# A change to a kernel

A Trainium2 kernel in raw Bass. Each change is traced through the code before it is run; then its result is given, and at the end why.

## The inputs

From the reference program:

~~~python
D_MODEL = 1024
BATCH = 1
SEQ = 512
DEPTH = 2
MLSTM_HEADS = 4
MLSTM_QK_DIM = 64
MLSTM_V_DIM = 128
MLSTM_QK_W = MLSTM_HEADS * MLSTM_QK_DIM
MLSTM_W = MLSTM_HEADS * MLSTM_V_DIM
MLSTM_CHUNK = 128
QK_CONV = 4
FORGET_BIAS = 3.0
ATTN_HEADS = 8
ATTN_KV_HEADS = 2
ATTN_HEAD_DIM = 64
ATTN_W = ATTN_HEADS * ATTN_HEAD_DIM
ATTN_KV_W = ATTN_KV_HEADS * ATTN_HEAD_DIM
WINDOW = 128
ROPE_THETA = 10000.0
MIX_W = MLSTM_W + ATTN_W
SPLITS = (MLSTM_QK_W, MLSTM_QK_W, MLSTM_W, MLSTM_W, 2 * MLSTM_HEADS, ATTN_W, ATTN_KV_W, ATTN_KV_W)
IN_W = sum(SPLITS)
D_FF = 2816
FFN_CONV = 3
EPS = 1e-6
GRID_W = 64
CTX_LEN = 256
D_MIX = D_MODEL
HEAD_DIM = 64
POOL_GROUPS = 4
POOL_WINDOWS = (2, 4, 8, 16)
POOL_DIM = D_MIX // 4
POOL_GROUP_DIM = POOL_DIM // POOL_GROUPS
NA_HEADS = (D_MIX - POOL_DIM) // 2 // HEAD_DIM
NA_DIM = NA_HEADS * HEAD_DIM
NA_KH = 8
NA_KW = 16
RET_HEADS = (D_MIX - POOL_DIM - NA_DIM) // HEAD_DIM
RET_DIM = RET_HEADS * HEAD_DIM
RET_CHUNK = 128
CONV_W = 3
def setup_inputs(seed=0):
    out = dict(first_inputs(seed))
    for name, value in second_inputs(seed + 1).items():
        if name != "x":
            out[name + "_2"] = value
    return out
def setup_inputs(seed=0):
    import zlib
    import numpy as np
    out = dict(_drawn_inputs(seed))
    spreads = {}
    factors = {'attn_sinks': 2.714,
     'b_mod_2': 3.808,
     'norm1_g_2': 8.0,
     'pool_scale_2': 8.0,
     'na_rpb_2': 31.717,
     'ret_decay_fwd_2': 3.651,
     'ret_decay_bwd_2': 3.618,
     'ret_gn_g_2': 8.0,
     'norm2_g_2': 8.0,
     'conv_b_2': 8.0,
     'final_g_2': 8.083}
    for name, (base, spread) in spreads.items():
        noise = np.random.default_rng([zlib.crc32(name.encode()), seed]).standard_normal(out[name].shape)
        drawn = base * np.exp(spread * noise) if base else spread * noise
        out[name] = __import__('jax').numpy.asarray(drawn.astype(out[name].dtype))
    for name, factor in factors.items():
        out[name] = (out[name] * factor).astype(out[name].dtype)
    return out
~~~

## The kernel

This version passes the check below. Parts that the changes do not touch are left out, as marked.

~~~python
from contextlib import ExitStack
import numpy as np
import concourse.bass as bass
from concourse import mybir
F32 = mybir.dt.float32
F32R = mybir.dt.float32r
ALU = mybir.AluOpType
ACT = mybir.ActivationFunctionType
AX = mybir.AxisListType
P = 128
D = 1024
DC = D // P
SEQ = 512
CTX = 256
TOK = SEQ + CTX
DEPTH = 2
EPS = 1e-6
FF = 2816
HALF = FF // P // 2
# ... lines 20 to 25 left out
NA_H = 6
RET_H = 6
# ... lines 28 to 48 left out
        self.sem = ctx.enter_context(nc.semaphore(name))
        self.base = 0
        self.n = 0
    def at(self, n):
        return n + self.base
# ... lines 54 to 56 left out
def later(n):
    return not isinstance(n, int) or n > 0
# ... lines 59 to 68 left out
def at(i, n=1):
    return slice(i, i + n) if isinstance(i, int) else bass.ds(i, n)
def build(nc, a, out):
    ctx = ExitStack()
    with ctx:
        base = (nc.sbuf_base + 31) // 32 * 32
        used = [base]
        def sb(name, shape, dt=F32, offset=None):
            size = 4 * int(np.prod(shape[1:]))
            if offset is None:
                offset = used[0]
                used[0] += (size + 31) // 32 * 32
            return nc.alloc_sbuf_tensor_at(name, shape, dt, offset=offset)
# ... lines 82 to 85 left out
        X = sb("X", [P, DC, TOK])
        o_h = used[0]
        HH = sb("HH", [P, DC, TOK], F32R)
        HL = sb("HL", [P, DC, TOK], F32R)
        o_big = room(N2 * TOK * 4)
        o_stage = used[0]
        STAGE = [sb(f"STAGE{s}", [P, HALF * P]) for s in range(2)]
        WH = [sb(f"WH{s}", [P, HALF * P], F32R) for s in range(2)]
        WL = [sb(f"WL{s}", [P, HALF * P], F32R) for s in range(2)]
        o_tmp = room(5 * TOK * 4)
        SQ = [sb(f"SQ{s}", [P, TOK], offset=o_tmp + s * TOK * 4) for s in range(2)]
        RSTD = sb("RSTD", [P, TOK], offset=o_tmp + 3 * TOK * 4)
        CG = sb("CG", [P, TOK], offset=o_tmp)
        CV = sb("CV", [P, TOK], offset=o_tmp + TOK * 4)
        T1 = [sb(f"T1{s}", [P, TOK], offset=o_tmp + s * TOK * 4) for s in range(2)]
        VEC1 = [sb(f"VEC1_{l}", [P, V1_N]) for l in range(DEPTH)]
        VEC2 = [sb(f"VEC2_{l}", [P, V2_N]) for l in range(DEPTH)]
        FIN = sb("FIN", [P, DC])
        CST1 = sb("CST1", [P, C1_N])
        CS = sb("CS", [P, C_SMALL])
        IDENT, BLK, RROT = CS[:, 0:128], CS[:, 128:256], CS[:, 256:384]
        MODBUF = [sb(f"MODBUF{i}", [P, DC, P], offset=o_stage + i * HALF * P * 4) for i in range(6)]
        ONES = sb("ONES", [P, P])
        EPSC = sb("EPSC", [P, 1])
        ZERO = sb("ZERO", [P, 1])
        MEAN = sb("MEAN", [P, P])
        MODS = [sb(f"MOD{l}", [P, 48, 2]) for l in range(DEPTH)]
        A1S = [sb(f"A1_{l}", [P, DC, 2]) for l in range(DEPTH)]
        A2S = [sb(f"A2_{l}", [P, DC, 2]) for l in range(DEPTH)]
# ... lines 115 to 120 stand in the diff
        GH = sb("GH", [P, HALF, TOK], F32R, offset=o_big)
        GL = sb("GL", [P, HALF, TOK], F32R, offset=o_big + HALF * TOK * 4)
        GH1 = sb("GH1", [P, HALF, SEQ], F32R, offset=o_big)
        GL1 = sb("GL1", [P, HALF, SEQ], F32R, offset=o_big + HALF * SEQ * 4)
        Y = sb("Y", [P, DC, SEQ], offset=o_big + 2 * HALF * SEQ * 4)
        PS = [ctx.enter_context(nc.psum_tensor(f"PS{i}", [P, 1024], F32)) for i in range(4)]
        sig = {}
        def S(name):
            if name not in sig:
                sig[name] = Signal(nc, ctx, name)
            return sig[name]
        def block():
            return nc.Block(no_gpsimd_drain=True)
        def done(**counts):
            for name, n in counts.items():
                S(name).base += n
                S(name).n = 0
        def load(pairs):
            loaded = S("small_loaded")
            with block() as b:
                @b.sync
                def _(sp):
                    for dst, src in pairs:
                        sp.dma_start(dst, src).then_inc(loaded.sem, 16)
                    sp.wait_ge(loaded.sem, loaded.at(16 * len(pairs)))
# ... lines 146 to 161 left out
        loaded = [S("w_loaded0"), S("w_loaded1")]
        w_hi, w_lo, acc_done, acc_free = S("w_hi"), S("w_lo"), S("acc_done"), S("acc_free")
        own_done, tap_done, silu_done = S("own_done"), S("tap_done"), S("silu_done")
        gated, g_hi, g_lo = S("gated"), S("g_hi"), S("g_lo")
        sq_done, sq_summed, log_done, rstd_done = S("sq_done"), S("sq_summed"), S("log_done"), S("rstd_done")
        t_done, h_hi, h_lo, added = S("t_done"), S("h_hi"), S("h_lo"), S("added")
        def stream_sync(sp, segments):
            for seg, g, _ in place(segments):
                def body(t, s):
                    if later(t + g - 1):
# ... lines 172 to 175 left out
        def split_high(act, g, s, size):
            act.wait_ge(loaded[s].sem, loaded[s].at((g - s) * 8 + 16))
            act.activation(WH[s][:, 0:size], STAGE[s][:, 0:size], ACT.Copy).then_inc(w_hi.sem, 1)
# ... lines 179 to 189 left out
        def stream_act(act, segments):
            for seg, g, after in place(segments):
                tokens, j0 = seg.tokens, seg.half * HALF
                def rows(t, s):
# ... lines 194 to 197 left out
                    if seg.squares:
                        act.wait_ge(acc_free.sem, acc_free.at(t + g + 1))
                        if later(t - 1):
                            act.wait_ge(sq_summed.sem, sq_summed.at(t - 1))
                        act.activation(SQ[s][:, 0:tokens], seg.squares(t), ACT.Square).then_inc(sq_done.sem, 1)
                def hidden(t, s, j):
                    buf = (CG, CV)[s]
                    act.wait_ge(acc_done.sem, acc_done.at(t + g + 1))
                    if later(j + j0):
# ... lines 207 to 212 left out
                    if s == 1:
# ... lines 214 to 216 left out
                        act.activation(seg.gh[:, at(j), 0:tokens].rearrange("p a t -> p (a t)"),
                                       CV[:, 0:tokens], ACT.Copy).then_inc(g_hi.sem, 1)
# ... lines 219 to 267 left out
        def stream_pe(pe, segments):
            for seg, g, _ in place(segments):
# ... lines 270 to 276 left out
                def body(t, s):
                    pe.wait_ge(w_lo.sem, w_lo.at(t + g + 1))
                    if later(t + g - 1):
# ... lines 280 to 290 left out
                    if seg.squares and later(t):
# ... lines 292 to 308 left out
        def normed_stream(segments, tokens, scale, shift, fresh=False, gain=None):
# ... lines 310 to 315 left out
            with block() as b:
                @b.sync
                def _(sp):
                    stream_sync(sp, segments)
# ... lines 320 to 346 left out
                def _(dve):
                    if gain:
                        dve.wait_ge(rstd_done.sem, rstd_done.at(1))
                        y_scaled = S("y_scaled")
# ... lines 351 to 400 left out
        def update_x(gain):
            y_scaled = S("y_scaled")
            with block() as b:
                @b.scalar
                def _(act):
                    rstd_act(act, 1, SEQ, 0)
                @b.vector
                def _(dve):
                    dve.wait_ge(rstd_done.sem, rstd_done.at(1))
                    for c in range(DC + 1):
                        if c < DC:
                            dve.scalar_tensor_tensor(out=Y[:, c, :], in0=Y[:, c, :], scalar=gain(c),
                                                     in1=RSTD[:, 0:SEQ], op0=ALU.mult,
                                                     op1=ALU.mult).then_inc(y_scaled.sem, 1)
                        if c:
                            dve.wait_ge(y_scaled.sem, y_scaled.at(c))
                            dve.tensor_tensor(X[:, c - 1, 0:SEQ], X[:, c - 1, 0:SEQ], Y[:, c - 1, :],
                                              ALU.add).then_inc(added.sem, 1)
            done(log_done=1, rstd_done=1, y_scaled=DC, added=DC)
        def split_stream(src, chunks, tokens, segments):
            first = segments[0]
            first.ready = (h_lo, 0)
            with block() as b:
                @b.sync
                def _(sp):
                    stream_sync(sp, segments)
                @b.scalar
                def _(act):
                    for c, z in enumerate(chunks):
                        act.activation(HH[:, c, 0:tokens], src[:, z, 0:tokens], ACT.Copy).then_inc(h_hi.sem, 1)
                    split_high(act, 0, 0, first.size)
                    split_high(act, 1, 1, first.size)
                    stream_act(act, segments)
                @b.vector
                def _(dve):
                    for c, z in enumerate(chunks):
                        dve.wait_ge(h_hi.sem, h_hi.at(c + 1))
                        dve.tensor_tensor(HL[:, c, 0:tokens], src[:, z, 0:tokens],
                                          HH[:, c, 0:tokens].bitcast(F32), ALU.subtract).then_inc(h_lo.sem, 1)
                    split_low(dve, 0, 0, first.size)
                    split_low(dve, 1, 1, first.size)
                    stream_dve(dve, segments)
                @b.tensor
                def _(pe):
                    stream_pe(pe, segments)
            done(**stream_counts(segments), h_hi=DC, h_lo=DC)
        def region(offset, size):
            at_, end = [offset], offset + size
            def take(name, shape):
# ... lines 450 to 452 left out
                return sb(name, shape, offset=o)
# ... lines 454 to 465 left out
        PW = [b1(f"PW{i}", [P, 4, PAIR]) for i in range(2)]
        PTT = [b1(f"PTT{i}", [P, 2 * SEQ]) for i in range(2)]
# ... lines 468 to 479 stand in the diff
                if later(t - RING + 1):
# ... lines 481 to 494 stand in the diff
            VEC, MOD = VEC2[l], MODS[l]
            mod_sum = S("mod_sum")
            with block() as b:
                @b.vector
                def _(dve):
                    mod_add(dve, l, MLSTM_TILES.start, MOD_N, MOD_LATE).then_inc(mod_sum.sem, 1)
                    dve.wait_ge(mod_sum.sem, mod_sum.at(1))
                    for dst, scale, gain in ((A1S[l], 1, V2_N1), (A2S[l], 4, V2_N2)):
                        dve.scalar_tensor_tensor(
                            out=dst[:], in0=MOD[:, scale * DC:(scale + 1) * DC, :], scalar=1.0,
                            in1=VEC[:, gain:gain + DC].unsqueeze(2).broadcast_to([P, DC, 2]),
                            op0=ALU.add, op1=ALU.mult)
            done(mod_sum=1)
        def mix1_prepare(VEC, l):
            vt_ps, vt_free, rot_ps, rot_free = S("vt_ps"), S("vt_free"), S("rot_ps"), S("rot_free")
            own_done, conv_done = S("own_done"), S("conv_done")
            rope = [AQ1, AQ1 + 1, AQ1 + 2, AQ1 + 3, AK1]
            with block() as b:
                @b.sync
                def _(sp):
                    mod_sync(sp, l, PREPARE_TILES)
                @b.tensor
                def _(pe):
                    pe.matmul(PS[3][0:4, 0:SEQ], CST1[:, C1_SELF:C1_SELF + 4], Z1[:, GT1, :],
                              start=True, stop=True)
                    for i in range(4):
                        if later(i - 1):
                            pe.wait_ge(vt_free.sem, vt_free.at(i - 1))
                        for c in range(4):
                            ins = pe.transpose(PS[i % 2][:, c * P:c * P + P],
                                               Z1[:, V1 + c, i * P:i * P + P], IDENT)
                        ins.then_inc(vt_ps.sem, 1)
                    for i in range(4):
# ... lines 528 to 541 stand in the diff
                        act.wait_ge(vt_ps.sem, vt_ps.at(i + 1))
                        act.activation(VT[:, i, :], PS[i % 2][:, 0:SEQ], ACT.Copy).then_inc(vt_free.sem, 1)
                    for c in range(4):
# ... lines 545 to 548 left out
                    act.activation(AVT[:].rearrange("p a b -> p (a b)"), PS[2][:, 0:SEQ],
                                   ACT.Copy).then_inc(vt_free.sem, 1)
                    act.activation(Z1[:, O1:O1 + 4, :], Z1[:, O1:O1 + 4, :], ACT.Sigmoid)
# ... lines 552 to 557 stand in the diff
                    for c in range(4):
                        dve.wait_ge(own_done.sem, own_done.at(c + 1))
                        for k in range(3):
# ... lines 561 to 577 left out
        def mix1_gates(VEC, l):
            abs_done, exp_done, ln_done, scans, gt_ps = (S("abs_done"), S("exp_done"), S("ln_done"),
                                                         S("scan_step"), S("gt_ps"))
            with block() as b:
                @b.vector
                def _(dve):
                    scan_step = S("scan_step")
# ... lines 585 to 601 left out
                    dve.scalar_tensor_tensor(out=NM[0:4, :], in0=CUM[0:4, :], scalar=-1.0,
                                             in1=MX[0:4, :], op0=ALU.mult, op1=ALU.subtract).then_inc(scan_step.sem, 1)
# ... lines 604 to 610 stand in the diff
                    mod_sync(sp, l, GATE_TILES)
                @b.scalar
                def _(act):
                    act.wait_ge(scans.sem, scans.at(1))
                    act.activation(AB[0:4, :], XF[0:4, :], ACT.Abs).then_inc(abs_done.sem, 1)
                    act.wait_ge(abs_done.sem, abs_done.at(1))
# ... lines 617 to 633 stand in the diff
                     "hsq_done", "hms_ps", "hln_done", "hrstd", "head_out")
            bc_ps, em_done, w_exp, w_done, s_ps, p_done, pv_done, den_step, hsq, hms, hln, hrstd, head_out = (
# ... lines 636 to 643 stand in the diff
                    mod_sync(sp, l, MLSTM_TILES)
                @b.tensor
                def _(pe):
                    def rows(h):
                        sel = CST1[0:4, C1_SELH + h * P:C1_SELH + (h + 1) * P]
                        if later(h):
                            pe.wait_ge(w_exp.sem, w_exp.at(NB * h))
# ... lines 651 to 654 left out
                    def scores(n):
                        h, i = divmod(n, NB)
                        r, q = 64 * (h % 2), (i % 2) * SEQ
                        if later(n - 1):
# ... lines 659 to 664 left out
                    rows(0)
                    scores(0)
# ... lines 667 to 674 stand in the diff
                        if i == 0 and later(h):
                            pe.wait_ge(den_step.sem, den_step.at(4 * h))
                        w = PT[i % 2][:, 0:SEQ - i * P]
                        pe.matmul(PS[2][:, i * P:SEQ], VT[:, i, h * P:h * P + P], w,
                                  start=(i == 0), stop=(i == NB - 1))
                        pe.matmul(PS[2][:, SEQ + i * P:], ONES[:], w,
                                  start=(i == 0), stop=(i == NB - 1)).then_inc(pv_done.sem, 1)
                        if i == 1 and h > 0:
# ... lines 683 to 690 stand in the diff
                    def weights(h, i):
                        n = NB * h + i
                        if later(n - 1):
                            act.wait_ge(p_done.sem, p_done.at(n - 1))
                        act.activation(WT[i % 2][:, 0:SEQ - i * P], PS[0][:, i * P:SEQ], ACT.Exp,
                                       scale=-1.0, bias=GT[:, 4 * i + h:4 * i + h + 1]).then_inc(w_exp.sem, 1)
# ... lines 697 to 702 stand in the diff
                        act.activation(RSTD[:, 0:SEQ], PS[3][:, 0:SEQ], ACT.Ln, scale=float(D // P),
                                       bias=EPSC[:, 0:1]).then_inc(hln.sem, 1)
                        act.wait_ge(hln.sem, hln.at(h + 1))
                        act.activation(RSTD[:, 0:SEQ], RSTD[:, 0:SEQ], ACT.Exp, scale=-0.5).then_inc(hrstd.sem, 1)
                    for h in range(4):
# ... lines 708 to 710 left out
                        act.activation(EM[h % 2][:], PS[0][:, SEQ:], ACT.Exp).then_inc(em_done.sem, 1)
                        weights(h, 0)
# ... lines 713 to 718 stand in the diff
                @b.gpsimd
                def _(pool):
                    for n in range(N):
                        pool.wait_ge(w_exp.sem, w_exp.at(n + 1))
                        pool.affine_select(out=WT[n % 2][:, 0:P], in_=WT[n % 2][:, 0:P],
                                           compare_op=ALU.is_ge, fill=0.0, base=0, pattern=[[1, P]],
                                           channel_multiplier=-1).then_inc(w_done.sem, 1)
                @b.vector
                def _(dve):
                    def weigh(h, i):
                        n, q = NB * h + i, (i % 2) * SEQ
                        dve.wait_ge(s_ps.sem, s_ps.at(n + 1))
                        dve.wait_ge(w_done.sem, w_done.at(n + 1))
                        if later(n - 1):
                            dve.wait_ge(pv_done.sem, pv_done.at(n - 1))
# ... lines 734 to 736 left out
                    def divide(h):
                        dve.wait_ge(pv_done.sem, pv_done.at(NB * (h + 1)))
                        dve.wait_ge(em_done.sem, em_done.at(h + 1))
                        if later(h):
# ... lines 741 to 769 left out
            done(bc_ps=4, em_done=4, w_exp=16, w_done=16, s_ps=16, p_done=16, pv_done=16, den_step=16,
                 hsq_done=4, hms_ps=4, hln_done=4, hrstd=4, head_out=8)
        HSQ, DEN = SQ[0][:, 0:SEQ], SQ[1][:, 0:SEQ]
        def window_attention(VEC, l):
            names = ("s_ps", "masked", "max_step", "exp_done", "sink_exp", "norm_step", "pt_ps",
                     "pt_done", "pv_done", "o_done")
            s_ps, masked, max_step, exp_done, sink_exp, norm_step, pt_ps, pt_done, pv_done, o_done = (
                S(n) for n in names)
            units = [(n, kv) for n in range(4) for kv in range(2)]
            U = len(units)
# ... lines 780 to 782 left out
            with block() as b:
                @b.sync
                def _(sp):
                    mod_sync(sp, l, WINDOW_TILES)
                @b.tensor
                def _(pe):
                    def scores(u):
                        n, kv = units[u]
                        r = 64 * kv
                        if later(u - 1):
# ... lines 793 to 800 left out
                    def mixed(u):
# ... lines 802 to 804 left out
                        pe.wait_ge(pt_done.sem, pt_done.at(u + 1))
                        if later(u):
                            pe.wait_ge(o_done.sem, o_done.at(u))
# ... lines 808 to 811 left out
                        ins.then_inc(pv_done.sem, 1)
                    scores(0)
                    scores(1)
# ... lines 815 to 822 stand in the diff
                        blocks = (0, 1) if n else (1,)
                        for m in blocks:
                            for j in range(4):
                                ins = pe.transpose(PS[2][:, m * SEQ + j * P:m * SEQ + j * P + P],
                                                   PW[u % 2][:, j, m * P:m * P + P], IDENT)
# ... lines 828 to 833 stand in the diff
                    def turned(u):
                        act.wait_ge(pt_ps.sem, pt_ps.at(u + 1))
                        if later(u - 1):
                            act.wait_ge(pv_done.sem, pv_done.at(u - 1))
                        b0 = 0 if units[u][0] else SEQ
                        act.activation(PTT[u % 2][:, b0:], PS[2][:, b0:], ACT.Copy).then_inc(pt_done.sem, 1)
                    for u, (n, kv) in enumerate(units):
# ... lines 841 to 845 left out
                                                 accum_out=SUMS[u % 2][:, j:j + 1])
                        ins.then_inc(exp_done.sem, 1)
# ... lines 848 to 853 stand in the diff
                    max_step, norm_step = S("max_step"), S("norm_step")
                    def masked_max(u):
# ... lines 856 to 859 left out
                        if later(u - 1):
# ... lines 861 to 875 left out
                    def store_rows(u):
                        n, kv = units[u]
                        r = 64 * kv
                        dve.wait_ge(pv_done.sem, pv_done.at(u + 1))
                        dve.tensor_copy(Z1[r:r + 64, AQ1:AQ1 + 4, n * P:n * P + P],
                                        PS[3][r:r + 64, 0:SEQ].rearrange("p (j q) -> p j q", j=4)
                                        ).then_inc(o_done.sem, 1)
                    masked_max(0)
                    for u, (n, kv) in enumerate(units):
                        lo = 0 if n else P
                        if u + 1 < U:
# ... lines 887 to 896 left out
                        dve.wait_ge(norm_step.sem, norm_step.next())
                        if u:
# ... lines 899 to 905 stand in the diff
        PP = [h2(f"PP{i}", [P, 2, PADN]) for i in range(5)]
        INV = h2("INV", [P, 2, TOK])
        PU = h2("PU", [P, 2, TOK])
        PWM = h2("PWM", [P, 2, P])
        def pooling(tokens, VEC):
            pads, copied, psum, y_ps, o_done = (S("pads"), S("copied"), S("pool_step"), S("y_ps"), S("o_done"))
            rs = ranges(tokens)
            with block() as b:
                @b.gpsimd
                def _(pool):
                    pool.memset(PP[0][:], 0.0).then_inc(pads.sem, 1)
                @b.scalar
                def _(act):
                    act.wait_ge(pads.sem, pads.at(1))
                    act.activation(PP[0][:, :, PADX:PADX + SEQ], Z[:, PO:PO + 2, 0:SEQ], ACT.Copy)
                    if tokens == TOK:
                        act.activation(PP[0][:, :, PADC:PADC + CTX], Z[:, PO:PO + 2, SEQ:TOK], ACT.Copy)
                    act.activation(ZERO[:], ZERO[:], ACT.Copy).then_inc(copied.sem, 1)
                    act.wait_ge(y_ps.sem, y_ps.at(2))
                    for c in range(2):
                        for t0, tn in rs:
                            act.activation(Z[:, PO + c, t0:t0 + tn], PS[c][:, t0:t0 + tn], ACT.Copy,
                                           scale=VEC[:, V2_PS + c:V2_PS + c + 1])
                @b.vector
                def _(dve):
                    pool_step = S("pool_step")
# ... lines 932 to 953 left out
                def _(pe):
                    pe.wait_ge(psum.sem, psum.at(4 + 4 * len(rs) + 2))
                    for c in range(2):
                        for t0, tn in rs:
                            ins = pe.matmul(PS[c][:, t0:t0 + tn], PWM[:, c, :], PU[:, c, t0:t0 + tn],
                                            start=True, stop=True)
                        ins.then_inc(y_ps.sem, 1)
# ... lines 961 to 970 left out
        def neighborhood(bias, layer, tokens):
            vt_ps, vt_free, vg_done = S("vt_ps"), S("vt_free"), S("vg_done")
            VG = [SQ[i][:].rearrange("p (c r g) -> p c r g", c=3, r=8) for i in range(2)]
            with block() as b:
                @b.scalar
                def _(act):
                    def gather(k):
                        if later(2 * k - 2):
                            act.wait_ge(vt_ps.sem, vt_ps.at(2 * k - 2))
                        for c in range(3):
                            ins = act.activation(VG[k % 2][:, c], grid(Z[:, NV + c, 0:SEQ], (0, 8), COL0[k], SPAN),
                                                 ACT.Copy)
# ... lines 983 to 985 left out
                    for g in range(10):
                        act.wait_ge(vt_ps.sem, vt_ps.at(g + 1))
                        act.activation(VTN[:, g, :], PS[g % 2][:, 0:3 * P], ACT.Copy).then_inc(vt_free.sem, 1)
                        if g % 2 and g // 2 + 2 < 4:
                            gather(g // 2 + 2)
                    for c in range(3):
                        for k in range(4):
                            act.activation(QP[:, c, k * P:k * P + P].rearrange("p (r g) -> p r g", r=8),
                                           grid(Z[:, NQ + c, 0:SEQ], (0, 8), 16 * k, 16), ACT.Copy, scale=0.125)
                    if tokens == TOK:
                        act.activation(QP[:, :, SEQ:TOK], Z[:, NQ:NQ + 3, SEQ:TOK], ACT.Copy, scale=0.125)
                @b.tensor
                def _(pe):
                    for g in range(10):
                        if later(g - 1):
                            pe.wait_ge(vt_free.sem, vt_free.at(g - 1))
                        pe.wait_ge(vg_done.sem, vg_done.at(min(g // 2 + 1, 4)))
                        for c in range(3):
                            if g < 8:
                                src = SQ[g // 2 % 2][:, c * PAIR + (g % 2) * P:c * PAIR + (g % 2) * P + P]
                            else:
                                src = Z[:, NV + c, SEQ + (g - 8) * P:SEQ + (g - 7) * P]
                            ins = pe.transpose(PS[g % 2][:, c * P:c * P + P], src, IDENT)
                        ins.then_inc(vt_ps.sem, 1)
# ... lines 1010 to 1012 left out
            U = len(units)
            names = ("s_ps", "masked", "max_step", "exp_done", "norm_step", "pt_ps", "pt_done",
                     "pv_done", "o_done", "bias_done")
            s_ps, masked, max_step, exp_done, norm_step, pt_ps, pt_done, pv_done, o_done, bias_done = (
                S(n) for n in names)
            bias_in = [S("bias_in0"), S("bias_in1")]
# ... lines 1019 to 1023 left out
            with block() as b:
                @b.sync
                def _(sp):
                    for h in range(NA_H):
                        if later(4 * (h - 1)):
                            sp.wait_ge(masked.sem, masked.at(4 * (h - 1)))
                        sp.dma_start(BM[h % 2][:], bias[layer * NA_H + h]).then_inc(bias_in[h % 2].sem, 16)
                @b.gpsimd
                def _(pool):
                    for h in range(NA_H):
                        pool.wait_ge(bias_in[h % 2].sem, bias_in[h % 2].at(16 * (h // 2 + 1)))
                        pool.tensor_tensor(BM[h % 2][:], BM[h % 2][:], CNM[:], ALU.add).then_inc(bias_done.sem, 1)
                @b.tensor
                def _(pe):
                    def scores(u):
                        h, k = units[u]
                        r = 64 * (h % 2)
                        if later(u - 3):
# ... lines 1042 to 1051 left out
                    def mixed(u):
# ... lines 1053 to 1055 left out
                        pe.wait_ge(pt_done.sem, pt_done.at(u + 1))
                        if later(u - 1):
                            pe.wait_ge(o_done.sem, o_done.at(u - 1))
# ... lines 1059 to 1063 left out
                        ins.then_inc(pv_done.sem, 1)
                    scores(0)
                    scores(1)
                    for u, (h, k) in enumerate(units):
                        if u + 2 < U:
                            scores(u + 2)
                        pe.wait_ge(norm_step.sem, norm_step.at(2 * u + 2))
                        if later(u - 1):
                            pe.wait_ge(pt_done.sem, pt_done.at(u - 1))
                        blocks = range(4) if local(k) else (2, 3)
                        for m in blocks:
                            ins = pe.transpose(PS[2][:, u % 2 * SEQ + m * P:u % 2 * SEQ + m * P + P], PN[u % 2][:, m * P:m * P + P], IDENT)
# ... lines 1076 to 1078 left out
                    mixed(U - 1)
                @b.scalar
                def _(act):
                    def turned(u):
                        lo, o = (0 if local(units[u][1]) else PAIR), u % 2 * SEQ
                        act.wait_ge(pt_ps.sem, pt_ps.at(u + 1))
                        if later(u - 1):
                            act.wait_ge(pv_done.sem, pv_done.at(u - 1))
                        act.activation(PTN[u % 2][:, lo:], PS[2][:, o + lo:o + SEQ], ACT.Copy).then_inc(pt_done.sem, 1)
                    for u, (h, k) in enumerate(units):
                        lo = 0 if local(k) else PAIR
                        act.wait_ge(max_step.sem, max_step.at(u + 1))
                        if later(u - 1):
# ... lines 1092 to 1096 left out
                    turned(U - 1)
                @b.vector
                def _(dve):
                    norm_step = S("norm_step")
                    n_masked = [0]
                    def masked_max(u):
# ... lines 1103 to 1105 left out
                        if local(k):
# ... lines 1107 to 1111 left out
                            if later(n_masked[0]):
                                dve.wait_ge(masked.sem, masked.at(n_masked[0]))
                        if later(u - 1):
# ... lines 1115 to 1117 left out
                    def store_rows(u):
                        h, k = units[u]
                        o = u % 2 * SEQ
                        dve.wait_ge(pv_done.sem, pv_done.at(u + 1))
# ... lines 1122 to 1128 left out
                        dve.tensor_copy(dst, src).then_inc(o_done.sem, 1)
                    masked_max(0)
                    for u, (h, k) in enumerate(units):
                        if u + 1 < U:
# ... lines 1133 to 1141 left out
                    store_rows(U - 1)
            done(s_ps=U, masked=24, max_step=U, exp_done=U, norm_step=2 * U, pt_ps=U, pt_done=U,
                 pv_done=U, o_done=U, bias_done=NA_H, bias_in0=48, bias_in1=48)
# ... lines 1145 to 1154 left out
        ROT = sb("ROT", [P, SEQ], offset=o_tmp)
        KDEC = [SM[:, 80:84], SM[:, 84:88]]
        def retention(tokens, VEC):
            rot_ps, rot_free, vt_ps, vt_free = S("rot_ps"), S("rot_free"), S("vt_ps"), S("vt_free")
            rope = [RQ, RQ + 1, RQ + 2, RK, RK + 1, RK + 2]
            jobs = [(VR[:, g, :], RV, g * P) for g in range(6)] + [(KR[:, g, :], RK, SEQ + g * P) for g in range(2)]
            with block() as b:
                @b.tensor
                def _(pe):
                    for n, c in enumerate(rope):
                        if later(n - 1):
                            pe.wait_ge(rot_free.sem, rot_free.at(n - 1))
                        pe.matmul(PS[n % 2 + 2][:, 0:SEQ], RROT, Z[:, c, 0:SEQ],
                                  start=True, stop=True).then_inc(rot_ps.sem, 1)
                    for g, (_, chunk, t0) in enumerate(jobs):
                        if later(g - 1):
                            pe.wait_ge(vt_free.sem, vt_free.at(g - 1))
                        for c in range(3):
                            ins = pe.transpose(PS[g % 2][:, c * P:c * P + P], Z[:, chunk + c, t0:t0 + P], IDENT)
                        ins.then_inc(vt_ps.sem, 1)
                @b.scalar
                def _(act):
                    for g, (dst, _, _) in enumerate(jobs):
                        act.wait_ge(vt_ps.sem, vt_ps.at(g + 1))
                        act.activation(dst, PS[g % 2][:, 0:3 * P], ACT.Copy).then_inc(vt_free.sem, 1)
                @b.vector
                def _(dve):
                    rot_step = S("rot_step")
                    for n, c in enumerate(rope):
                        dve.wait_ge(rot_ps.sem, rot_ps.at(n + 1))
                        dve.tensor_tensor(ROT[:], PS[n % 2 + 2][:, 0:SEQ], CR[:, CR_SIN:CR_SIN + SEQ],
                                          ALU.mult).then_inc(rot_free.sem, 1)
                        dve.tensor_tensor(Z[:, c, 0:SEQ], Z[:, c, 0:SEQ], CR[:, CR_COS:CR_COS + SEQ],
                                          ALU.mult).then_inc(rot_step.sem, 1)
                        dve.wait_ge(rot_step.sem, rot_step.next())
                        dve.wait_ge(rot_free.sem, rot_free.at(n + 1))
                        dve.tensor_tensor(Z[:, c, 0:SEQ], Z[:, c, 0:SEQ], ROT[:], ALU.add).then_inc(rot_step.sem, 1)
                        dve.wait_ge(rot_step.sem, rot_step.next())
            done(rot_ps=6, rot_free=6, vt_ps=8, vt_free=8, rot_step=12)
            NB = SEQ // P
            per = NB + (2 if tokens == TOK else 0)
            names = ("decay_exp", "decay_step", "st_ps", "s_ps", "p_done", "pv_done", "y_done")
            decay_exp, decay_step, st_ps, s_ps, p_done, pv_done, y_done = (S(n) for n in names)
            DSTEPS = 3 + 4 + 2 + 2
            N = RET_H * per
            with block() as b:
# ... lines 1201 to 1219 left out
                def _(pe):
                    def states(h):
                        r = 64 * (h % 2)
                        pe.wait_ge(decay_step.sem, decay_step.at(DSTEPS * h + 9))
                        for d in range(2):
                            for g in range(2):
                                ins = pe.matmul(PS[3][r:r + 64, SEQ + 64 * d:SEQ + 64 * d + 64],
                                                KD[h % 2][:, 2 * d + g, :], VR[:, NB + g, h * 64:h * 64 + 64],
                                                start=(g == 0), stop=(g == 1))
                        ins.then_inc(st_ps.sem, 1)
                    def scores(n):
                        h, i = divmod(n, per)
                        r, c = 64 * (h % 2), h // 2
                        if later(n - 1):
                            pe.wait_ge(p_done.sem, p_done.at(n - 1))
                        t0, tn, kb = (0, SEQ, i) if i < NB else (SEQ, CTX, i - NB)
# ... lines 1236 to 1239 left out
                    for n in range(N):
# ... lines 1241 to 1244 left out
                        if i == 0:
                            pe.wait_ge(decay_step.sem, decay_step.at(DSTEPS * (h + 1)))
                            if later(h - 1):
# ... lines 1248 to 1252 left out
                        dst, tn = (PS[2][r:r + 64, 0:SEQ], SEQ) if i < NB else (PS[2][r:r + 64, SEQ:SEQ + CTX], CTX)
                        pe.matmul(dst, VR[:, i, h * 64:h * 64 + 64], PR[n % 2][:, 0:tn],
                                  start=(i == NB), stop=(i == NB - 1 or i == per - 1)).then_inc(pv_done.sem, 1)
# ... lines 1256 to 1258 left out
                def _(dve):
# ... lines 1260 to 1286 left out
                    for n in range(N):
# ... lines 1288 to 1291 left out
                        if later(n - 1):
                            dve.wait_ge(pv_done.sem, pv_done.at(n - 1))
                        tn, kb = (SEQ, i) if i < NB else (CTX, i - NB)
# ... lines 1295 to 1301 left out
                        if i == per - 1:
                            dve.wait_ge(pv_done.sem, pv_done.at(per * (h + 1)))
# ... lines 1304 to 1307 left out
            U = per * RET_H
            done(decay_exp=RET_H, decay_step=DSTEPS * RET_H, st_ps=RET_H, s_ps=U, p_done=U, pv_done=U, y_done=RET_H)
            mean_ps, centred, sq_done, var_ps, ln_done, rstd, out_step = (
                S("mean_ps"), S("centred"), S("sq_done"), S("var_ps"), S("log_done"), S("rstd_done"), S("out_step"))
            rs = ranges(tokens)
            with block() as b:
                @b.tensor
                def _(pe):
                    for c in range(3):
                        for t0, tn in rs:
                            ins = pe.matmul(PS[0][:, t0:t0 + tn], BLK, Z[:, RQ + c, t0:t0 + tn], start=True, stop=True)
                        ins.then_inc(mean_ps.sem, 1)
                        pe.wait_ge(sq_done.sem, sq_done.at(c + 1))
                        for t0, tn in rs:
                            ins = pe.matmul(PS[1][:, t0:t0 + tn], BLK, SQ[0][:, t0:t0 + tn], start=True, stop=True)
                        ins.then_inc(var_ps.sem, 1)
                @b.scalar
                def _(act):
                    act.activation(Z[:, RG:RG + 3, 0:tokens], Z[:, RG:RG + 3, 0:tokens], ACT.Silu)
                    for c in range(3):
                        act.wait_ge(centred.sem, centred.at(c + 1))
                        act.activation(SQ[0][:, 0:tokens], Z[:, RQ + c, 0:tokens], ACT.Square).then_inc(sq_done.sem, 1)
                        act.wait_ge(var_ps.sem, var_ps.at(c + 1))
                        act.activation(RSTD[:, 0:tokens], PS[1][:, 0:tokens], ACT.Ln,
                                       bias=EPSC[:, 0:1]).then_inc(ln_done.sem, 1)
                        act.wait_ge(ln_done.sem, ln_done.at(c + 1))
                        act.activation(RSTD[:, 0:tokens], RSTD[:, 0:tokens], ACT.Exp, scale=-0.5).then_inc(rstd.sem, 1)
                @b.vector
                def _(dve):
                    out_step = S("out_step")
# ... lines 1338 to 1350 left out
        with block() as b:
            @b.gpsimd
            def _(pool):
                filled = S("filled")
                pool.memset(ONES[:], 1.0).then_inc(filled.sem, 1)
                pool.wait_ge(filled.sem, filled.next())
                pool.memset(MEAN[:], 1.0 / D).then_inc(filled.sem, 1)
                pool.wait_ge(filled.sem, filled.next())
                pool.memset(EPSC[:], EPS).then_inc(filled.sem, 1)
                pool.wait_ge(filled.sem, filled.next())
                pool.memset(ZERO[:], 0.0).then_inc(filled.sem, 1)
                pool.wait_ge(filled.sem, filled.next())
# ... lines 1363 to 1365 left out
        with block() as b:
            @b.scalar
            def _(act):
                act.activation(SC[:], CC[:], ACT.Silu)
        def zero(c, st):
            return ZERO[:, 0:1]
        def store(z, tokens, first=0):
            def put(act, t, acc):
                return act.activation(z[:, at(t + first), 0:tokens].rearrange("p a t -> p (a t)"),
                                      acc[:, 0:tokens], ACT.Copy)
# ... lines 1376 to 1447 left out
            def _(act):
                rstd_act(act, 1, SEQ, 0)
            @b.vector
            def _(dve):
                dve.wait_ge(rstd_done.sem, rstd_done.at(1))
                for c in range(DC):
                    dve.scalar_tensor_tensor(out=X[:, c, 0:SEQ], in0=X[:, c, 0:SEQ], scalar=FIN[:, c:c + 1],
                                             in1=RSTD[:, 0:SEQ], op0=ALU.mult, op1=ALU.mult).then_inc(fin.sem, 1)
            @b.sync
            def _(sp):
                for c in range(DC):
                    sp.wait_ge(fin.sem, fin.at(c + 1))
                    sp.dma_start(out[:, c, :], X[:, c, 0:SEQ]).then_inc(out_stored.sem, 16)
                sp.wait_ge(out_stored.sem, 16 * DC)
# ... lines 1462 to 1492 left out
        for t0, n in ((0, SEQ), (SEQ, CTX)):
# ... lines 1494 to 1619 left out
~~~

## The check

Each version is built for the chip and then run in the instruction-level simulator with its race detector on. The run must end, and the outputs must be finite and agree with the reference within bounds. A version can fail by a data race, a semaphore race, a deadlock, NaN or inf, wrong values, a read of memory that it has not written, or a refusal by the build. The simulator fills memory that was never written with NaN and refuses most reads of bytes that still belong to an earlier tile.

## Change 1, to the kernel above

~~~diff
--- before.py
+++ after.py
@@ -115,6 +115,7 @@
         CC = sb("CC", [P, DC, 2])
         SC = sb("SC", [P, DC, 2])
         SM = sb("SM", [P, 256])
+        MROW = sb("MROW", [P, 3 * P])
         assert used[0] <= nc.sbuf_usable_end, used[0]
         Z = sb("Z", [P, N2, TOK], offset=o_big)
         Z1 = sb("Z1", [P, N1, SEQ], offset=o_big)
@@ -468,12 +469,11 @@
         GT = SM[:, 0:16]
         RING = 6
         mod_in = [S(f"mod_in{i}") for i in range(RING)]
-        mod_done = S("mod_done")
+        mod_done, mod_copied, mod_turned = S("mod_done"), S("mod_copied"), S("mod_turned")
         MOD_N = 6 * D // P
-        PREPARE_TILES, GATE_TILES = range(0, 6), range(6, 14)
-        MLSTM_TILES, WINDOW_TILES = range(14, 30), range(30, MOD_N)
-        MOD_EARLY = PS[1][:, SEQ:SEQ + 2 * MOD_N]
-        MOD_LATE = PS[3][:, SEQ:SEQ + 2 * MOD_N]
+        PREPARE_TILES, GATE_TILES = range(0, 6), range(6, 15)
+        MLSTM_TILES, WINDOW_TILES = range(15, 30), range(30, MOD_N)
+        MOD_EARLY, MOD_LATE = PS[1][:, SEQ:], PS[3][:, SEQ:]
         def mod_sync(sp, l, tiles):
             first = tiles.start + RING if tiles.start else 0
             for t in range(first, min(tiles.stop + RING, MOD_N)):
@@ -481,14 +481,29 @@
                     sp.wait_ge(mod_done.sem, mod_done.at(t - RING + 1))
                 sp.dma_start(MODBUF[t % RING][:].rearrange("p k m -> p (k m)"),
                              a["w_mod"][l * MOD_N + t]).then_inc(mod_in[t % RING].sem, 16)
-        def mod_pe(pe, t, ps):
-            pe.wait_ge(mod_in[t % RING].sem, mod_in[t % RING].at(16 * (t // RING + 1)))
-            for k in range(DC):
-                ins = pe.matmul(ps[:, 2 * t:2 * t + 2], MODBUF[t % RING][:, k, :], SC[:, k, :],
-                                start=(k == 0), stop=(k == DC - 1))
-            ins.then_inc(mod_done.sem, 1)
+        def mod_rows(pe, g, ps):
+            if later(g):
+                pe.wait_ge(mod_copied.sem, mod_copied.at(g))
+            for i in range(3):
+                t = 3 * g + i
+                pe.wait_ge(mod_in[t % RING].sem, mod_in[t % RING].at(16 * (t // RING + 1)))
+                for k in range(DC):
+                    ins = pe.matmul(ps[0:2, i * P:i * P + P], SC[:, k, :], MODBUF[t % RING][:, k, :],
+                                    start=(k == 0), stop=(k == DC - 1))
+                ins.then_inc(mod_done.sem, 1)
+        def mod_copy(act, g, ps):
+            act.wait_ge(mod_done.sem, mod_done.at(3 * g + 3))
+            if later(g):
+                act.wait_ge(mod_turned.sem, mod_turned.at(g))
+            act.activation(MROW[0:2, :], ps[0:2, 0:3 * P], ACT.Copy).then_inc(mod_copied.sem, 1)
+        def mod_turn(pe, g, ps):
+            pe.wait_ge(mod_copied.sem, mod_copied.at(g + 1))
+            for i in range(3):
+                c = 3 * P + 2 * (3 * g + i)
+                ins = pe.transpose(ps[:, c:c + 2], MROW[0:2, i * P:i * P + P], IDENT[0:2, 0:2])
+            ins.then_inc(mod_turned.sem, 1)
         def mod_add(dve, l, t0, t1, ps):
-            return dve.tensor_tensor(MODS[l][:, t0:t1, :], ps[:, 2 * t0:2 * t1].rearrange("p (t c) -> p t c", c=2),
+            return dve.tensor_tensor(MODS[l][:, t0:t1, :], ps[:, 3 * P + 2 * t0:3 * P + 2 * t1].rearrange("p (t c) -> p t c", c=2),
                                      VEC2[l][:, V2_BM + t0:V2_BM + t1].unsqueeze(2).broadcast_to([P, t1 - t0, 2]),
                                      ALU.add)
         def mod_out(l):
@@ -528,14 +543,14 @@
                         ins = pe.transpose(PS[2][:, i * P:i * P + P], Z1[:, AV1, i * P:i * P + P], IDENT)
                     ins.then_inc(vt_ps.sem, 1)
                     for n, c in enumerate(rope):
-                        if n > 1:
-                            mod_pe(pe, n - 2, MOD_EARLY)
+                        if n == 3:
+                            mod_rows(pe, 0, MOD_EARLY)
                         if later(n - 1):
                             pe.wait_ge(rot_free.sem, rot_free.at(n - 1))
                         pe.matmul(PS[n % 2 + 2][:, SEQ:2 * SEQ], CST1[:, C1_RP:C1_RP + P], Z1[:, c, :],
                                   start=True, stop=True).then_inc(rot_ps.sem, 1)
-                    for t in PREPARE_TILES[3:]:
-                        mod_pe(pe, t, MOD_EARLY)
+                    mod_turn(pe, 0, MOD_EARLY)
+                    mod_rows(pe, 1, MOD_EARLY)
                 @b.scalar
                 def _(act):
                     for i in range(4):
@@ -552,6 +567,8 @@
                     for c in range(4):
                         act.wait_ge(conv_done.sem, conv_done.at(3 * c + 3))
                         act.activation(QK[:, c, :], QK[:, c, :], ACT.Silu)
+                    mod_copy(act, 0, MOD_EARLY)
+                    mod_copy(act, 1, MOD_EARLY)
                 @b.vector
                 def _(dve):
                     conv_done, rot_step = S("conv_done"), S("rot_step")
@@ -604,7 +621,7 @@
                     dve.wait_ge(scan_step.sem, scan_step.next())
                     dve.wait_ge(gt_ps.sem, gt_ps.at(1))
                     dve.tensor_copy(GT, PS[3][:, SEQ:SEQ + 16])
-                    dve.wait_ge(mod_done.sem, mod_done.at(GATE_TILES.stop))
+                    dve.wait_ge(mod_turned.sem, mod_turned.at(GATE_TILES.stop // 3))
                     mod_add(dve, l, 0, GATE_TILES.stop, MOD_EARLY)
                 @b.sync
                 def _(sp):
@@ -617,17 +634,21 @@
                     act.activation(AB[0:4, :], AB[0:4, :], ACT.Exp, scale=-1.0).then_inc(exp_done.sem, 1)
                     act.wait_ge(exp_done.sem, exp_done.at(1))
                     act.activation(AB[0:4, :], AB[0:4, :], ACT.Ln, bias=ONES[0:4, 0:1]).then_inc(ln_done.sem, 1)
+                    for g in (2, 3, 4):
+                        mod_copy(act, g, MOD_EARLY)
                 @b.tensor
                 def _(pe):
-                    for t in GATE_TILES[:-2]:
-                        mod_pe(pe, t, MOD_EARLY)
+                    for g in (2, 3):
+                        mod_turn(pe, g - 1, MOD_EARLY)
+                        mod_rows(pe, g, MOD_EARLY)
                     pe.wait_ge(scans.sem, scans.at(5))
                     for i in range(4):
                         ins = pe.transpose(PS[3][:, SEQ + 4 * i:SEQ + 4 * i + 4],
                                            GG[0:4, i * P:i * P + P], IDENT[0:4, 0:4])
                     ins.then_inc(gt_ps.sem, 1)
-                    for t in GATE_TILES[-2:]:
-                        mod_pe(pe, t, MOD_EARLY)
+                    mod_turn(pe, 3, MOD_EARLY)
+                    mod_rows(pe, 4, MOD_EARLY)
+                    mod_turn(pe, 4, MOD_EARLY)
             done(scan_step=7, abs_done=1, exp_done=1, ln_done=1, gt_ps=1)
         def mlstm(VEC, l):
             names = ("bc_ps", "em_done", "w_exp", "w_done", "s_ps", "p_done", "pv_done", "den_step",
@@ -636,8 +657,6 @@
                 S(n) for n in names)
             NB = SEQ // P
             N = 4 * NB
-            mod_at = {0: MLSTM_TILES[0:3], NB: MLSTM_TILES[3:6], 2 * NB: MLSTM_TILES[6:9],
-                      3 * NB: MLSTM_TILES[9:12]}
             with block() as b:
                 @b.sync
                 def _(sp):
@@ -667,8 +686,10 @@
                     scores(1)
                     for n in range(N):
                         h, i = divmod(n, NB)
-                        for t in mod_at.get(n, ()):
-                            mod_pe(pe, t, MOD_LATE)
+                        if i == 0:
+                            if h:
+                                mod_turn(pe, 4 + h, MOD_LATE)
+                            mod_rows(pe, 5 + h, MOD_LATE)
                         pe.wait_ge(p_done.sem, p_done.at(n + 1))
                         if n + 2 < N:
                             scores(n + 2)
@@ -683,8 +704,8 @@
                             mean_square(h - 1)
                         if i == 2 and h < 3:
                             rows(h + 1)
-                    for t in MLSTM_TILES[12:]:
-                        mod_pe(pe, t, MOD_LATE)
+                    mod_turn(pe, 8, MOD_LATE)
+                    mod_rows(pe, 9, MOD_LATE)
                     mean_square(3)
                 @b.scalar
                 def _(act):
@@ -697,6 +718,7 @@
                     def head_rstd(h):
                         act.wait_ge(den_step.sem, den_step.at(4 * h + 4))
                         act.activation(HSQ, HT[:], ACT.Square).then_inc(hsq.sem, 1)
+                        mod_copy(act, 6 + h, MOD_LATE)
                         act.wait_ge(hms.sem, hms.at(h + 1))
                         if later(h):
                             act.wait_ge(head_out.sem, head_out.at(2 * h - 1))
@@ -713,6 +735,8 @@
                         weights(h, 1)
                         if h:
                             head_rstd(h - 1)
+                        else:
+                            mod_copy(act, 5, MOD_LATE)
                         weights(h, 2)
                         weights(h, 3)
                     head_rstd(3)
@@ -815,8 +839,9 @@
                     for u, (n, kv) in enumerate(units):
                         if u + 2 < U:
                             scores(u + 2)
-                        for t in WINDOW_TILES[2 * u + 2 if u else 0:2 * u + 4]:
-                            mod_pe(pe, t, MOD_LATE)
+                        if u < 6:
+                            mod_turn(pe, 9 + u, MOD_LATE)
+                            mod_rows(pe, 10 + u, MOD_LATE)
                         pe.wait_ge(norm_step.sem, norm_step.at(3 * u + 3))
                         if later(u):
                             pe.wait_ge(pt_done.sem, pt_done.at(u))
@@ -828,6 +853,8 @@
                         ins.then_inc(pt_ps.sem, 1)
                         if u:
                             mixed(u - 1)
+                        if u == 6:
+                            mod_turn(pe, 15, MOD_LATE)
                     mixed(U - 1)
                 @b.scalar
                 def _(act):
@@ -848,6 +875,8 @@
                         act.activation(SE[u % 2], SE[u % 2], ACT.Exp).then_inc(sink_exp.sem, 1)
                         if u:
                             turned(u - 1)
+                        if u < 6:
+                            mod_copy(act, 10 + u, MOD_LATE)
                     turned(U - 1)
                 @b.vector
                 def _(dve):
@@ -899,7 +928,7 @@
                             store_rows(u - 1)
                     store_rows(U - 1)
             done(s_ps=U, masked=U, max_step=4 * U, exp_done=U, sink_exp=U, norm_step=3 * U, pt_ps=U,
-                 pt_done=U, pv_done=U, o_done=U, mod_done=MOD_N,
+                 pt_done=U, pv_done=U, o_done=U, mod_done=MOD_N, mod_copied=MOD_N // 3, mod_turned=MOD_N // 3,
                  **{f"mod_in{i}": 16 * (MOD_N // RING) for i in range(RING)})
         PADX, PADC, PADN = 8, SEQ + 24, TOK + 32
         h2 = region(o_h, 2 * DC * TOK * 4)
~~~

### Trace

1. The diff, in order.
 - MROW: new SBUF tensor [128, 384] fp32, 1536 bytes per partition.
 - New semaphores mod_copied and mod_turned. GATE_TILES becomes 6..14 and MLSTM_TILES 15..29. MOD_EARLY and MOD_LATE become the upper banks of PS[1] and PS[3].
 - mod_pe is replaced by mod_rows (rows at columns 0..383 of the bank), mod_copy (PSUM to MROW) and mod_turn (three [2,128] transposes into columns 384+2t). mod_add reads 384+2·t0 onward.
 - prepare: groups 0, 1. gates: groups 2..4, with the DVE wait on mod_turned. mlstm: groups 5..9. window: groups 10..15. done() gains two counts of 16.

2. Shapes. MOD_N = 6·1024/128 = 48 tiles, 16 groups of 3. Columns 384+2·47+1 = 479 < 512, so everything stays in one 2 KiB bank. In the row matmul the stationary operand is SC[:, k, :] (128×2) and the moving one MODBUF[:, k, :] (128×128), output 2×128 at ps[0:2]: row c, column m, the transpose of the former [128,2]. The turn takes MROW[0:2, 128] to [128, 2] with IDENT[0:2,0:2]. Tile t lands at 384+2t, where mod_add reads. The operands are fp32 and partitions start at 0; legal.

3. Accumulation flags. Does a start in row i+1 spoil row i? Tile i is finished before tile i+1 starts, and `first_mm` clears bits, not data, as the Trainium skill states on its PSUM page. Turned columns are never accumulated. Each row group starts with start=True. Closed.

4. DMA ring. mod_sync waits for mod_done t−5 before loading tile t. mod_done still counts once per tile in order. Prepare loads tiles 0..11 and consumes 0..5. Tile 11 needs mod_done 6: met by group 1. Gates: first = 12, stop = 15+6 = 21, tile 20 needs mod_done 15: groups 2..4 give 15. MLSTM: 21..35, tile 35 needs 30: groups 5..9. Window: 36..47, tile 47 needs 42. Closed. The first tiles start at 0 where `tiles.start` is 0.

5. Prepare, running PE and ACT. At n=3 mod_rows(0) writes PS[1] upper; no wait for g=0. After the loop mod_turn(0) waits mod_copied 1. mod_copy(0) sits at the end of ACT's list, after four SiLUs that wait conv_done 12. Does DVE's conv or rope wait for PE work placed after mod_turn? The rope matmuls all precede it, and V transposes too. conv_done rests on own_done from ACT, earlier in its stream. So ACT reaches mod_copy(0), mod_done 3 was issued, and PE proceeds. mod_rows(1) waits mod_copied 1; mod_copy(1) waits mod_done 6 and mod_turned 1. No cycle.

6. Bank conflict inside PS[1] upper in prepare: the V transposes use PS[0], PS[1] columns 0..511 (lower bank), the AV1 transposes PS[2] columns 0..511, and rope uses PS[2], PS[3]. PE and ACT therefore alternate. mod_copy(1) waits mod_done 6, after turn(0) in PE order, and mod_turned 1. Closed for the bank.

7. MROW ordering. mod_copy(g) rewrites MROW after mod_turned g, so the turn of g−1 has read it. mod_turn(g) waits mod_copied g+1. Single buffer safe.

8. Gates. PE: turn(1), rows(2), turn(2), rows(3), wait scans 5, GT transposes, turn(3), rows(4), turn(4). ACT: Abs waits scans 1, Exp, Ln, then copies 2, 3, 4. Turn(1) needs mod_copied 2, given by prepare's last ACT work. Rows(2) waits mod_copied 2. Turn(2) waits copied 3, from ACT after Ln. Do Abs/Ln need PE? scans 1 is DVE's. DVE needs ln_done and then later gt_ps 1; scans 5 precedes gt_ps. Closed. DVE's mod_add waits mod_turned 5 = 15//3; the last PE touch of PS[1] upper is turn(4). mod_add adds tiles 0..14.

9. GT in PS[3] upper (columns 512..527) is read by DVE after gt_ps; MOD_LATE first written in mlstm after block end. Is PS[3] upper otherwise used in mlstm? Printed: mean_square output read as PS[3][:, 0:SEQ], PS[0] rows and EM, PS[2] pv; scores use q = (i%2)·SEQ in some left-out bank, as before. The former MOD_LATE range was the same bank in PS[3], and its access by PE alone met whatever left-out lines do. Score tiles with two 512 halves occupy one whole PS tensor; with PS[0], PS[2], PS[3] taken that is PS[1], after mod_add. Consistent.

10. mlstm deadlock. PE at n=0: rows(5), waits mod_copied 5, met. At n=4: turn(5) waits copied 6, which is mod_copy(5) by ACT in h=0 after weights(0,1). Then rows(6). At n=8: turn(6) needs copied 7: mod_copy(6), inside head_rstd(0), run in ACT's h=1 after weights(1,1). head_rstd(0) waits den_step 4, needing pv_done 4, done by n=3. weights(1,1) waits p_done n−1 = 4, i.e. units 0..3; its first wait is bc_ps from rows(1) at n=2. Mod_copy(6) waits mod_done 21, from rows(6) at n=4, and mod_turned 6, also n=4. Good.

11. Middle order: hms 1 comes from mean_square(0) at n=5, past rows(6). n=4 needs p_done 5, from weights(1,0); available. mean_square waits hsq, incremented before mod_copy. Closed. At n=8: turn(6), rows(7); copy(7) in head_rstd(1). n=12: turn(7), rows(8); copy(8) in head_rstd(2). After the loop: turn(8) needs copied 9, mod_copy(8), which ACT reaches after weights(3,1): p_done 12 at most, fine; it needs mod_done 27, from n=12. rows(9) precedes mean_square(3). head_rstd(3): Square needs den_step 16, copy(9) waits mod_done 30 and mod_turned 9. Both precede mean_square(3). Closed.

12. PE within n=4: does anything stop ACT reaching mod_copy(5)? weights(0,1) has no p_done wait (later(0) false), and rows(0) was issued. mod_copy(5) waits mod_done 18 from n=0 and mod_turned 5. Closed.

13. mlstm's PS[3] upper alternates PE and ACT as in step 6; mean_square writes PS[3] lower, another bank. head_rstd's Square then mod_copy touch different memory.

14. Window. u=0: turn(9) waits copied 10, done in mlstm. rows(10) waits copied 10. ACT at u=0: exps, then copy(10) needs mod_done 33 and mod_turned 10. At u=1 PE: turn(10) waits copied 11, ACT's end of u=0. ACT at u=0 needs max_step, from scores(0), issued. At u=1 ACT does turned(0), needing pt_ps 1 from PE u=0, then copy(11). PE u=2: turn(11) waits copied 12; ACT's turned(0) waits only pt_ps 1; ACT's exp for u=1 needs scores(1). PE u=1 needs norm_step 6, after ACT's exp 1, which comes first. u=5: turn(14), rows(15); copy(15) at ACT u=5. u=6: turn(15) after mixed(5).

15. mixed(u−1) needs pt_done u, by ACT turned(u−1) at iteration u, before copy(10+u). No cycle. Does window use PS[3] upper? store_rows reads PS[3][r:r+64, 0:SEQ], lower bank; transposes fill both halves of PS[2]; scores for four heads by 256 columns fit whole PS[0] and PS[1]. Closed.

16. mod_out's mod_add reads MOD_LATE tiles 15..47 in a later block, after turn(15). done: mod_turned 16, mod_copied 16, mod_done 48 all add up. Within layer 2 `later(g)` for g=0 skips the wait: MOD_EARLY's bank and MROW were last touched in earlier blocks.

17. Same-engine question: ACT's mod_copy reading ps has waits. PE turn writes 384.. while rows write 0..383 on one engine; in order. IDENT is loaded at setup.

18. Space. MROW adds 1536 bytes; the assert on used[0] guards it. The total cannot be formed, as sizes of V1_N, C1_N, N2 are left out. Later region() tensors use explicit offsets. The growth is small.

19. SC was read as moving before and is filled by SiLU in a setup block. Numerics: fp32 transposes are exact copies, so the values remain. The riskiest access is the single MROW; `mod_turned.at(g)` and `mod_copied.at(g + 1)` order it. The forecast is a pass, with the unseen space total as the remaining risk.

Verdict before the run: it passes the check (chance of passing: 82 in 100).

### Result

The version passed the check.

## Why change 1 passed

A near version was refused by the build:

~~~text
ValueError: I-767 (InstTensorCopy): ins[0], tensor 'PS1', is in PSUM, which the Pool engine (nc.gpsimd) cannot read or write, and the compiler refuses it. Issue this instruction on nc.vector or nc.scalar, or give it a tensor in SBUF
  line 1425, in build: mix1_prepare(VEC, l)
  line 554, in mix1_prepare: @b.gpsimd
  line 557, in _: mod_copy(pool, g, MOD_EARLY)
  line 498, in mod_copy: pool.tensor_copy(MROW[0:2, :], ps[0:2, 0:3 * P]).then_inc(mod_copied.sem, 1)
~~~

From that version to this one:

~~~diff
--- before.py
+++ after.py
@@ -492,9 +492,9 @@
                                     start=(k == 0), stop=(k == DC - 1))
                 ins.then_inc(mod_done.sem, 1)
-        def mod_copy(pool, g, ps):
-            pool.wait_ge(mod_done.sem, mod_done.at(3 * g + 3))
+        def mod_copy(act, g, ps):
+            act.wait_ge(mod_done.sem, mod_done.at(3 * g + 3))
             if later(g):
-                pool.wait_ge(mod_turned.sem, mod_turned.at(g))
-            pool.tensor_copy(MROW[0:2, :], ps[0:2, 0:3 * P]).then_inc(mod_copied.sem, 1)
+                act.wait_ge(mod_turned.sem, mod_turned.at(g))
+            act.activation(MROW[0:2, :], ps[0:2, 0:3 * P], ACT.Copy).then_inc(mod_copied.sem, 1)
         def mod_turn(pe, g, ps):
             pe.wait_ge(mod_copied.sem, mod_copied.at(g + 1))
@@ -552,8 +552,4 @@
                     mod_turn(pe, 0, MOD_EARLY)
                     mod_rows(pe, 1, MOD_EARLY)
-                @b.gpsimd
-                def _(pool):
-                    for g in range(2):
-                        mod_copy(pool, g, MOD_EARLY)
                 @b.scalar
                 def _(act):
@@ -572,4 +568,6 @@
                         act.wait_ge(conv_done.sem, conv_done.at(3 * c + 3))
                         act.activation(QK[:, c, :], QK[:, c, :], ACT.Silu)
+                    mod_copy(act, 0, MOD_EARLY)
+                    mod_copy(act, 1, MOD_EARLY)
                 @b.vector
                 def _(dve):
@@ -637,4 +635,6 @@
                     act.wait_ge(exp_done.sem, exp_done.at(1))
                     act.activation(AB[0:4, :], AB[0:4, :], ACT.Ln, bias=ONES[0:4, 0:1]).then_inc(ln_done.sem, 1)
+                    for g in (2, 3, 4):
+                        mod_copy(act, g, MOD_EARLY)
                 @b.tensor
                 def _(pe):
@@ -650,8 +650,4 @@
                     mod_rows(pe, 4, MOD_EARLY)
                     mod_turn(pe, 4, MOD_EARLY)
-                @b.gpsimd
-                def _(pool):
-                    for g in (2, 3, 4):
-                        mod_copy(pool, g, MOD_EARLY)
             done(scan_step=7, abs_done=1, exp_done=1, ln_done=1, gt_ps=1)
         def mlstm(VEC, l):
@@ -723,4 +719,5 @@
                         act.wait_ge(den_step.sem, den_step.at(4 * h + 4))
                         act.activation(HSQ, HT[:], ACT.Square).then_inc(hsq.sem, 1)
+                        mod_copy(act, 6 + h, MOD_LATE)
                         act.wait_ge(hms.sem, hms.at(h + 1))
                         if later(h):
@@ -739,4 +736,6 @@
                         if h:
                             head_rstd(h - 1)
+                        else:
+                            mod_copy(act, 5, MOD_LATE)
                         weights(h, 2)
                         weights(h, 3)
@@ -749,7 +748,4 @@
                                            compare_op=ALU.is_ge, fill=0.0, base=0, pattern=[[1, P]],
                                            channel_multiplier=-1).then_inc(w_done.sem, 1)
-                        if n % NB == 1:
-                            mod_copy(pool, 5 + n // NB, MOD_LATE)
-                    mod_copy(pool, 9, MOD_LATE)
                 @b.vector
                 def _(dve):
@@ -861,8 +857,4 @@
                             mod_turn(pe, 15, MOD_LATE)
                     mixed(U - 1)
-                @b.gpsimd
-                def _(pool):
-                    for g in range(10, 16):
-                        mod_copy(pool, g, MOD_LATE)
                 @b.scalar
                 def _(act):
@@ -884,4 +876,6 @@
                         if u:
                             turned(u - 1)
+                        if u < 6:
+                            mod_copy(act, 10 + u, MOD_LATE)
                     turned(U - 1)
                 @b.vector
~~~

The change first brings matmul rows out of PSUM before they can be transposed, and that copy is where it could most easily break. `act.activation(MROW[0:2, :], ps[0:2, 0:3 * P], ACT.Copy)` reads `PS1` on the Scalar engine, which may read PSUM.

The near version issued `pool.tensor_copy(MROW[0:2, :], ps[0:2, 0:3 * P])` in its `@b.gpsimd` block. The build stopped at that instruction, reached through `mix1_prepare`, saying that Pool cannot read or write PSUM. The message states the rule and the Trainium skill's PSUM page agrees. The other Pool copies, the second one in prepare and those in the gates, mlstm and window blocks, read the same kind of operand; their refusal is likely but not run, since the build stopped at the first.

Moving the copies put them into Scalar's existing stream, so their places had to avoid waiting on later PE work. `mod_copy(act, 6 + h, MOD_LATE)` stands after the Square that raises `hsq` and before the wait on `hms`. Its `mod_done` and `mod_turned` come from PE work ahead of `mean_square(h)`. `mod_turned.at(g)` protects MROW from early overwriting, and `mod_copied.at(g + 1)` makes PE read it only once filled.

On a chip. No chip run of this version is shown, and a pass in the simulator leaves that open.

The trace in hindsight. The forecast was right. Steps 5, 7, 8, 10 to 12 and 14 decided the ordering: each recounted value holds, such as `mod_done` 21 and `mod_turned` 6 for copy 6. The gap is that step 2 settled operand legality for the matmul and the turn, yet no step asked whether the engine issuing `mod_copy` may read PSUM, the point on which the near version was refused. Step 9's score bank, step 15's score layout and step 17's loading of IDENT rested on left-out lines, as did the source of `own_done` in step 5. The pass settles those doubts and step 18's unformed space total for the checker only.

To carry over. When a change adds a copy of matmul results out of PSUM, check that its engine may access PSUM (Scalar or Vector, not Pool). Then check that its place in that engine's stream does not wait on PE work that itself waits on something later in the stream.
